# A change to a kernel

A Trainium2 kernel in Tile. Each change is traced through the code before it is run; then its result is given, and at the end why.

## The inputs

From the reference program:

~~~python
D_MODEL = 1024
BATCH = 1
SEQ = 1024
DEPTH = 2
N_META = 16
N_A_LAYERS = DEPTH // 2
N_B_LAYERS = DEPTH - N_A_LAYERS
POOL_WINDOWS = (2, 4, 8, 16)
N_POOL_GROUPS = len(POOL_WINDOWS)
POOL_GROUP_DIM = D_MODEL // N_POOL_GROUPS
HEAD_DIM = 64
N_Q_HEADS = D_MODEL // HEAD_DIM
N_KV_HEADS = max(1, N_Q_HEADS // 8)
GROUP = N_Q_HEADS // N_KV_HEADS
ATTN_DIM = N_Q_HEADS * HEAD_DIM
KV_DIM = N_KV_HEADS * HEAD_DIM
WINDOW = 128
BLOCK = 128
N_BUCKETS = 32
MAX_DISTANCE = 128
D_FF = (((8 * D_MODEL + 2) // 3 + 255) // 256) * 256
EPS = 1e-6
PAD_FRONT = (-N_META) % BLOCK
kernel_name = "yoco_pool_swa_sink_hybrid"
_drawn_inputs = setup_inputs
def setup_inputs(seed: int = 0) -> dict:
    key = jax.random.key(seed)
    ks = jax.random.split(key, 24)
    f32 = jnp.float32
    def nrm(k, shape, scale):
        return jax.random.normal(k, shape, f32) * scale
    def gain(k, shape):
        return jnp.ones(shape, f32) + 0.05 * jax.random.normal(k, shape, f32)
    return {
        "x": nrm(ks[0], (BATCH, SEQ, D_MODEL), 1.0),
        "meta_tokens": nrm(ks[1], (N_META, D_MODEL), 1.0),
        "norm_mix_pre": gain(ks[2], (DEPTH, D_MODEL)),
        "norm_mix_post": gain(ks[3], (DEPTH, D_MODEL)),
        "norm_ffn_pre": gain(ks[4], (DEPTH, D_MODEL)),
        "norm_ffn_post": gain(ks[5], (DEPTH, D_MODEL)),
        "pool_w": nrm(ks[6], (N_A_LAYERS, N_POOL_GROUPS, POOL_GROUP_DIM, POOL_GROUP_DIM), POOL_GROUP_DIM ** -0.5),
        "pool_scale": gain(ks[7], (N_A_LAYERS, D_MODEL)) + 0.05 * jax.random.normal(ks[8], (N_A_LAYERS, D_MODEL), f32),
        "kv_norm": gain(ks[9], (D_MODEL,)),
        "w_k": nrm(ks[10], (D_MODEL, KV_DIM), D_MODEL ** -0.5),
        "b_k": nrm(ks[11], (KV_DIM,), 0.02),
        "w_v": nrm(ks[12], (D_MODEL, KV_DIM), D_MODEL ** -0.5),
        "b_v": nrm(ks[13], (KV_DIM,), 0.02),
        "w_q": nrm(ks[14], (N_B_LAYERS, D_MODEL, ATTN_DIM), D_MODEL ** -0.5),
        "b_q": nrm(ks[15], (N_B_LAYERS, ATTN_DIM), 0.02),
        "w_o": nrm(ks[16], (N_B_LAYERS, ATTN_DIM, D_MODEL), ATTN_DIM ** -0.5),
        "b_o": nrm(ks[17], (N_B_LAYERS, D_MODEL), 0.02),
        "sinks": nrm(ks[18], (N_B_LAYERS, N_Q_HEADS), 0.5),
        "rel_bias": nrm(ks[19], (N_BUCKETS, N_Q_HEADS), 0.3),
        "w_gate_up": nrm(ks[20], (DEPTH, D_MODEL, 2 * D_FF), D_MODEL ** -0.5),
        "w_down": nrm(ks[21], (DEPTH, D_FF, D_MODEL), D_FF ** -0.5),
    }
def setup_inputs(seed=0):
    import zlib
    import numpy as np
    out = dict(_drawn_inputs(seed))
    spreads = {}
    factors = {'b_k': 44.238, 'b_q': 5.253, 'sinks': 8.0}
    for name, (base, spread) in spreads.items():
        noise = np.random.default_rng([zlib.crc32(name.encode()), seed]).standard_normal(out[name].shape)
        drawn = base * np.exp(spread * noise) if base else spread * noise
        out[name] = __import__('jax').numpy.asarray(drawn.astype(out[name].dtype))
    for name, factor in factors.items():
        out[name] = (out[name] * factor).astype(out[name].dtype)
    return out
~~~

## The kernel

This version passes the check below. Parts that the changes do not touch are left out, as marked.

~~~python
import math
from contextlib import ExitStack
import concourse.bass as bass
import concourse.tile as tile
from concourse import mybir
from concourse.masks import make_identity
from concourse._compat import with_exitstack
F32 = mybir.dt.float32
F32R = mybir.dt.float32r
AF = mybir.ActivationFunctionType
ALU = mybir.AluOpType
P = 128
D = 1024
NK = D // P
L = 1040
NMETA = 16
DFF = 2816
NF = DFF // P
NH = 16
EPS = 1e-6
NEG = -1.0e30
WINDOWS = (2, 4, 8, 16)
CA = ((0, 528, 264), (528, 512, 512))
CB = ((16, 512, 512), (528, 512, 512))
C3 = float(3.0 * 2.0 ** (-2.0 / 3.0))
LNA = float(math.log(2.0) / -3.0)
(V_PRE0, V_POST0, V_FPRE0, V_FPOST0, V_KV, V_PRE1, V_POST1, V_FPRE1, V_FPOST1,
 V_SCALE, V_BO, V_BQ) = (8 * i for i in range(12))
V_BK, V_BV, V_SINK, NV = 96, 97, 98, 114
EW = 368
E_FROM, E_TO = 112, 256
BW = 240
WARM = 38
BASES = (0, 240, 480, 720, 800)
SQ_BUFS = 3
TAIL_POOL = ((0, 2, 4, 6), (0, 2, 4, 6), (1, 4))
TAIL_SUMMED = (8, 0)
TAIL_LAG = (1, 5, 0)
TAIL_AHEAD = (0, 0, 1)
SQUARE_DVE = ((0, 1),)
LO_POOL = ((1, 1), (2, 1))
MBAND_ENG = 'vggg'
TAIL = (slice(0, 256), slice(256, 512))
Q_FIRST = (12, 12)
ON_DVE = ("S2", "A22")
AHEAD = 2
FILL = (0.6, 3.8, 0.4)
FILL_S = 2.0
FILL_0 = (2.0, 4.0)
@with_exitstack
def trunk(ctx, tc, x_tok, x_ch, w_gu, w_dn, w_qkv, w_o, w_pool, vecs, bias, band, mband, out):
    nc = tc.nc
    PSUM = bass.MemoryType.PSUM
    cnt = [0]
    def name(s):
        cnt[0] += 1
        return f"{s}_{cnt[0]}"
    def pool(nm, bufs, side="left", space=None):
        kw = {} if space is None else {"space": space}
        if space is None:
            kw["side"] = side
        return tc.tile_pool(name=nm, bufs=bufs, reuse_waits="tile", **kw)
    dram = ctx.enter_context(tc.tile_pool(name="dram", bufs=1, space=bass.MemoryType.DRAM))
# ... lines 64 to 69 left out
    nrp = ctx.enter_context(pool("nrp", 1))
    ctx.enter_context(tc.manual_schedule(engines={nc.tensor.engine}))
    xs, actd, held_d = {}, {}, {}
    for st in range(3):
        for c in range(2):
            xs[st, c] = dram.tile([P, NK, CA[c][1]], F32, name=f"xs{st}{c}")
    for layer, ch in enumerate((CA, CB)):
        for c in range(2):
            actd[layer, c] = dram.tile([P, NF, ch[c][1]], F32, name=f"act{layer}{c}")
        held_d[layer] = dram.tile([P, Q_FIRST[layer], 2, ch[0][1]], F32, name=f"held{layer}")
    vec = const.tile([P, NV], F32, name="vec")
    nc.sync.dma_start(vec, vecs)
    nvec = const.tile([P, NV], F32, name="nvec")
    nc.vector.tensor_scalar(nvec, vec, -1.0, None, op0=ALU.mult)
    ones = const.tile([P, P], F32, name="ones")
    nc.vector.memset(ones, 1.0 / D)
    ident = const.tile([P, P], F32, name="ident")
    make_identity(nc, ident)
    epsb = const.tile([P, 1], F32, name="epsb")
    nc.vector.memset(epsb, EPS)
    lnab = const.tile([P, 1], F32, name="lnab")
# ... lines 91 to 93 left out
    def step():
        try:
            passed.append(next(background[0]))
        except StopIteration:
            background.pop(0)
            passed.clear()
    def tick(k=1):
        for _ in range(k):
            if background:
                step()
    def drain(mark=None):
        while background and (mark is None or mark not in passed):
            step()
    def push(gen):
        background.append(gen)
        return gen
    def drain_to(gen):
        while any(g is gen for g in background):
            step()
    def lnexp_table(after):
        ld = nc.scalar.preload_act_table_set("natural_log_exp_and_others")
        if after is not None:
            tc.add_manual_dep(ld.ins, after.ins.name,
                              mybir.DependencyInfo(mybir.DependencyClass.NoSync, mybir.DependencyReason.DATA),
                              reason="table for the norm")
        return ld
    def banks_of(newbank, n, s):
        return [(newbank()[:, :s], slice(i, i + s)) for i in range(0, n, s)]
    def mm3(ps, wh, wl, xh, xl, first, last):
        for a, b, st, sp in ((wh, xh, first, False), (wh, xl, False, False), (wl, xh, False, last)):
            for t, sl in ps:
                nc.tensor.matmul(t, a, b[:, sl], start=st, stop=sp)
    def split(hi, lo, src, eng=None):
        nc.scalar.copy(hi, src)
        (eng or nc.vector).tensor_tensor(lo, src, hi.bitcast(F32), op=ALU.subtract)
    def load_w(src, gain=None, pl=None, tag="w8", eng=None):
        w = (pl or wp).tile([P, 2, 1024], F32R, tag=tag, name=name("w8"))
        raw = rawp.tile([P, 1024], F32, tag="raw", name=name("raw"))
        nc.sync.dma_start(raw, src)
        if gain is not None:
            k = gain.shape[-1]
            v = raw.rearrange("p (k n) -> p k n", k=k)
            nc.gpsimd.tensor_tensor(v, v, gain.unsqueeze(2).to_broadcast([P, k, 1024 // k]), op=ALU.mult)
        split(w[:, 0], w[:, 1], raw, eng or nc.gpsimd)
        return w
    def rstd(msrc, n, h, dst, after):
        l = tmp.tile([P, n], F32, tag="sq", name=name("l"), bufs=SQ_BUFS)
        with tc.issue_after(lnexp_table(after).ins):
            for m, sl in msrc:
                nc.scalar.activation(l[:, sl], m, AF.Ln, bias=epsb)
            nc.scalar.activation(l, l, AF.Exp, bias=lnab, scale=-0.5)
        for m, sl in msrc:
            nc.vector.scalar_tensor_tensor(out=h[:, sl], in0=m, scalar=EPS, in1=l[:, sl], op0=ALU.add, op1=ALU.mult)
        nc.vector.tensor_tensor(h, h, l, op=ALU.mult)
        nc.vector.scalar_tensor_tensor(out=dst, in0=h, scalar=-C3, in1=l, op0=ALU.add, op1=ALU.mult)
    def mean_bc(ps, src, first=True, last=True):
        for t, sl in ps:
            mi = nc.tensor.matmul(t, ones, src[:, sl], start=first, stop=last)
        return mi
    class Squares:
        def __init__(self, n, s, newbank, eng=None, summed=None):
            self.n, self.s, self.newbank, self.eng = n, s, newbank, eng
            self.summed = (NK if summed is None else summed) if eng is not None else 0
            self.acc = tmp.tile([P, n], F32, tag="acc", name=name("acc"))
            self.k, self.wait, self.ps = 0, [], None
        def add(self, src):
            if self.summed and self.k == 0:
                nc.scalar.activation(self.acc, src, AF.Square)
            else:
                q = tmp.tile([P, self.n], F32, tag="sq", name=name("sq"), bufs=SQ_BUFS)
                nc.scalar.activation(q, src, AF.Square)
                if self.k < self.summed:
                    self.eng.tensor_tensor(self.acc, self.acc, q, op=ALU.add)
                else:
                    self.wait.append((q, self.k))
# ... lines 169 to 171 left out
        def start(self):
            if self.ps is None:
                self.ps = banks_of(self.newbank, self.n, self.s)
                if self.summed:
                    self.mi = mean_bc(self.ps, self.acc, True, self.summed == NK)
        def pop(self):
            self.start()
            q, k = self.wait.pop(0)
            self.mi = mean_bc(self.ps, q, k == 0, k == NK - 1)
        def mean(self):
            self.start()
            while self.wait:
                self.pop()
            return self.ps, self.mi, self.acc
    def whole(hi, lo):
        return lambda m: (hi[:, m], lo[:, m])
    def halves(t0, t1):
        return lambda m: ((t0, t1)[m // 4][:, m % 4], (t0, t1)[m // 4][:, 4 + m % 4])
    def split_x(dst, m, src, gpre, hi_eng="a"):
        hi, lo = dst(m)
        if gpre is None:
            if hi_eng == "v":
                nc.vector.tensor_copy(hi, src)
            else:
                nc.scalar.copy(hi, src)
            nc.vector.tensor_tensor(lo, src, hi.bitcast(F32), op=ALU.subtract)
        else:
            g = vec[:, gpre + m:gpre + m + 1]
# ... lines 200 to 203 left out
            nc.vector.scalar_tensor_tensor(out=lo, in0=src, scalar=g, in1=hi.bitcast(F32),
                                           op0=ALU.mult, op1=ALU.subtract)
    def follow(ins, prev):
        if prev is not None:
            tc.add_manual_dep(ins.ins, prev.ins.name,
                              mybir.DependencyInfo(mybir.DependencyClass.NoSync, mybir.DependencyReason.DATA),
                              reason="order of the blocks")
    def post_norm(sq, lag, y, cols, gpost, xsrc, xdst, pre_nr=None, nr_out=None, dst=None, gpre=None,
# ... lines 212 to 215 left out
        ps, mi, h = sq.mean()
        R = nrp.tile([P, n], F32, tag="R", name=name("R"))
        if pre_nr is None:
            rstd(ps, n, h, R, mi)
        else:
# ... lines 221 to 223 left out
            mi = nc.vector.tensor_tensor(R, R, pn, op=ALU.mult)
            rstd([(R, slice(0, n))], n, h, R, mi)
            nc.vector.tensor_tensor(R, R, pn, op=ALU.mult)
        for _ in range(lag_r):
# ... lines 228 to 231 left out
        prev, xl, late = None, {}, []
        op = ALU.subtract if pre_nr is None else ALU.add
        pairs = [(k, k + 4) if comb else (2 * k, 2 * k + 1) for k in range(4)]
        sl = [slice(a, b + 1, b - a) for a, b in pairs]
        def finish(z):
            k, i = divmod(z, 2)
# ... lines 238 to 246 left out
            if nr_out is not None:
                sq2.add(x)
            if i:
                nc.sync.dma_start(xdst[:, sl[k], cols], xl[k])
# ... lines 251 to 253 left out
        for z in range(NK):
            k, i = divmod(z, 2)
            m = pairs[k][i]
            if i == 0:
                if res is None:
                    xl[k] = xlp.tile([P, 2, n], F32, tag="xl", name=name("xl"))
# ... lines 260 to 281 left out
    def combine(k, x, gpre, n, X, x0):
        n0 = x0.shape[-1]
        g1 = xlp.tile([P, 2, n0], F32, tag="xl", name=name("g1"))
        g0 = xlp.tile([P, 2, n0], F32, tag="xl", name=name("g0"))
# ... lines 286 to 292 left out
        def out(w, src):
            split(X[w][:, k], X[w][:, 4 + k], src)
        nc.vector.tensor_tensor(g0[:, 0], g1[:, 0], g0[:, 0], op=ALU.subtract)
        out("T1", g0[:, 0])
        nc.vector.tensor_tensor(g1[:, 0], g1[:, 1], g1[:, 0], op=ALU.subtract)
        out("T3", g1[:, 0])
        out("B22", g1[:, 1])
        nc.vector.tensor_tensor(g1[:, 1], g1[:, 1], g0[:, 0], op=ALU.subtract)
        out("T2", g1[:, 1])
        nc.vector.tensor_tensor(g0[:, 1], g0[:, 1], g1[:, 1], op=ALU.subtract)
        out("T4", g0[:, 1])
    def load_x(dst, src, n, gpre, hi_eng="a"):
        for m in range(NK):
            if m % 2 == 0:
                xl = xlp.tile([P, 2, n], F32, tag="xl", name=name("xl"))
                nc.sync.dma_start(xl, src[:, m:m + 2])
            split_x(dst, m, xl[:, m % 2], gpre, hi_eng)
            yield
    def newbig(n, dt=F32R):
        return big.tile([P, NK, n], dt, tag="big", name=name("big"))
    def nr_tile(store, c, n):
        def f():
            store[c] = nrp.tile([P, n], F32, tag=f"nr{c}", name=name("nr"))
            return store[c]
        return f
    def gate_up(layer, chunks, X, nr, bank, extra, before, finish):
# ... lines 319 to 321 left out
        ring = [wp.tile([P, 2, 2, 512], F32R, tag="w8", name=name("ring")) for _ in range(4)]
        slots = [t[:, i] for t in ring for i in range(2)]
        def sv(t):
            return t[:, :n0].rearrange("p (a b) -> p a b", a=ns)
        def prod(b, w, x, first):
            for k in range(4):
                for z, (i, j) in enumerate(((0, 0), (0, 1), (1, 0))):
                    for a in range(ns):
                        nc.tensor.matmul(b[:, a, :s], w[:, i, k * P:k * P + P], X[x][:, 4 * j + k, a * s:a * s + s],
                                         start=first and k == 0 and z == 0, stop=k == 3 and z == 2,
                                         skip_group_check=not first)
                if k % 2:
                    tick()
        def raw_block(q, k2):
            raw = rawp.tile([P, 1024], F32, tag="raw", name=name("raw"))
            nc.sync.dma_start(raw, w_gu[layer, q, k2])
            return raw
        def gate0(b, t):
            nc.vector.tensor_tensor(sv(t), b[:, :, :s], sv(nr[0]), op=ALU.mult)
            nc.scalar.activation(t, t, AF.Silu, scale=-1.0)
# ... lines 342 to 344 left out
        def fetch(q, k2):
            if q < NF:
                if q % 2 == 0:
                    held_raw[q, k2] = raw_block(q, k2)
                else:
                    held_raw[q, k2] = more[:, k2]
                    nc.sync.dma_start(more[:, k2], w_gu[layer, q, k2])
        def raws(q):
            Q = blocks[q]
            if Q.w is None:
                G, U = held_raw.pop((q, 0)), held_raw.pop((q, 1))
                s1, s2 = (tmp.tile([P, 512], F32, tag="sq", name=name(x), bufs=SQ_BUFS) for x in ("s1", "s2"))
                A11, A12, A21, A22 = G[:, :512], G[:, 512:], U[:, :512], U[:, 512:]
                v(s1, A21, A22, op=ALU.add)
                v(A21, A11, A21, op=ALU.subtract)
                v(s2, A22, A21, op=ALU.subtract)
                Q.w = {"A11": A11, "A12": A12, "A22": A22, "S1": s1, "S2": s2, "S3": A21}
            return Q.w
        def operand(q, what):
            src = what() if callable(what) else raws(q)["S2" if what == "S4" else what]
            w = slots[count[0] % len(slots)]
            count[0] += 1
            split(w[:, 0], w[:, 1], src, nc.vector if what in ON_DVE else nc.gpsimd)
            if what == "S2":
                v(src, raws(q)["A12"], src, op=ALU.subtract)
            if what == ("A12" if q >= nfirst else "S2"):
                fetch(q + 2, 0)
            elif what == "A22":
                fetch(q + 2, 1)
            return w
        v = nc.vector.tensor_tensor
        count = [0]
        def run(jobs):
            ready = []
            for t, (_, _, job) in enumerate(jobs):
                while len(ready) < min(len(jobs), t + len(slots) - 1):
                    q, what, _ = jobs[len(ready)]
                    ready.append(operand(q, what))
                job(ready[t])
        def first(qs):
            jobs = []
            def p1(q):
                def job(w):
                    Q = blocks[q] = Block()
                    Q.b = bank()
                    prod(Q.b, w, "B11", True)
                    Q.s1 = tmp.tile([P, n0], F32, tag="tmp", name=name("s1"))
                    nc.scalar.copy(sv(Q.s1), Q.b[:, :, :s])
                    nc.sync.dma_start(held_d[layer][:, q, 0], Q.s1)
                return job
            def p2(q):
                def job(w):
                    Q = blocks[q]
                    prod(Q.b, w, "B21", False)
                    if q == 0:
                        finish()
                    t0 = tmp.tile([P, n0], F32, tag="tmp", name=name("t0"))
                    gate0(Q.b, t0)
                    nc.sync.dma_start(held_d[layer][:, q, 1], t0)
                return job
# ... lines 405 to 410 left out
            def weights(t):
                if t % 2 == 0:
                    pair[0] = rawp.tile([P, 2, 512], F32, tag="raw", name=name("raw"))
                    for i in range(2):
                        q, half, _ = jobs[t + i]
                        nc.sync.dma_start(pair[0][:, i], w_gu[layer, q, 0, :, 512 * half:512 * half + 512])
                return pair[0][:, t % 2]
            return [(q, lambda t=t: weights(t), job) for t, (q, half, job) in enumerate(jobs)]
        def steps(q):
            Q = blocks[q] = Block()
            Q.w, full = None, q >= Q_FIRST[layer]
            def held():
                Q.st = xlp.tile([P, 2, n0], F32, tag="xl", name=name("st"))
                Q.s1, Q.t0 = Q.st[:, 0], Q.st[:, 1]
            def p6(w):
                if not full:
                    held()
                    nc.sync.dma_start(Q.st, held_d[layer][:, q])
                Q.u2 = tmp.tile([P, n0], F32, tag="acc", name=name("u2"))
                Q.u3 = tmp.tile([P, n0], F32, tag="tmp", name=name("u3"))
                Q.b2 = bank()
                prod(Q.b2, w, "T2", True)
                v(sv(Q.u2), Q.b2[:, :, :s], sv(Q.s1), op=ALU.add)
            def p1(w):
                held()
                Q.b1 = bank()
                prod(Q.b1, w, "B11", True)
                nc.scalar.copy(sv(Q.s1), Q.b1[:, :, :s])
            def p2(w):
                prod(Q.b1, w, "B21", False)
                gate0(Q.b1, Q.t0)
            def p5(w):
                Q.b3 = bank()
                prod(Q.b3, w, "T1", True)
                v(sv(Q.u3), Q.b3[:, :, :s], sv(Q.u3), op=ALU.add)
            def p7(w):
                prod(Q.b2, w, "T3", False)
                v(sv(Q.u3), Q.b2[:, :, :s], sv(Q.s1), op=ALU.add)
            def p4(w):
                prod(Q.b2, w, "T4", False)
                v(sv(Q.s1), Q.b2[:, :, :s], sv(Q.s1), op=ALU.add)
                v(Q.s1, Q.s1, Q.t0, op=ALU.mult)
                nc.sync.dma_start(ad[0][:, q], Q.s1)
            def p3(w):
                prod(Q.b3, w, "B22", False)
                v(sv(Q.u2), Q.b3[:, :, :s], sv(Q.u2), op=ALU.add)
                t1, a1 = Q.u2[:, :n1], Q.u3[:, :n1]
                nc.gpsimd.tensor_tensor(t1, t1, nr[1], op=ALU.mult)
                nc.scalar.activation(t1, t1, AF.Silu, scale=-1.0)
                v(a1, a1, t1, op=ALU.mult)
                nc.sync.dma_start(ad[1][:, q], a1)
# ... lines 462 to 472 left out
        more = wp.tile([P, 2, 1024], F32, tag="w8", name=name("more"))
# ... lines 474 to 485 left out
    def down(layer, chunks, passes, newd, wd, a2, ar, done):
        z = [0]
        def wt():
            z[0] += 1
            return (wd if z[0] % 3 == 0 else wp).tile([P, 2, 1024], F32R, tag="w8", name=name("w8"))
        for c, cols, ms, late, latek in passes:
# ... lines 492 to 494 left out
            def mm(m, k):
                if m not in held:
                    held[m] = banks_of(newd, n, s)
                a, w = kept[k]
                o = (m - ms[0]) * P
                mm3(held[m], w[:, 0, o:o + P], w[:, 1, o:o + P], a[:, 0], a[:, 1], k == 0, k == NF - 1)
            for k in range(NF):
                nw = len(ms) * P
                w = wt()
                raw = rawp.tile([P, nw], F32, tag="raw", name=name("raw"))
                nc.sync.dma_start(raw, w_dn[layer, k * P:(k + 1) * P, ms[0] * P:ms[0] * P + nw])
                split(w[:, 0, :nw], w[:, 1, :nw], raw, nc.gpsimd)
                a = a2.tile([P, 2, n], F32R, tag="a2", name=name("a2"))
                at = ar.tile([P, n], F32, tag="ar", name=name("ar"))
# ... lines 509 to 523 left out
    def newbank():
        return cur["bank"]()
    y1p = pool("y1A", 1, "right")
    y1pool = y1p.__enter__()
    with pool("y0A", 1, "right") as y0pool, pool("wdA", 2, "right") as wd, pool("actA", 2) as actp, \
            pool("ppaA", 4, space=PSUM) as ppa, pool("ppdA", 4, space=PSUM) as ppd:
        def newa():
            return ppa.tile([P, 512], F32, tag="a", name=name("a"))
        def newd():
            return ppd.tile([P, 512], F32, tag="d", name=name("d"))
        cur["bank"] = newd
        lnexp_table(None)
        warm = newa()
        for i in range(WARM):
            nc.tensor.matmul(warm[:, :P], ones, ones, start=True, stop=True)
        E = actp.tile([P, 4, EW], F32R, tag="act", name="E")
        nb = 4 * (E_TO - E_FROM)
        first = y0pool.tile([P, nb + 2048], F32, tag="y", name="first")
        Ef = first[:, :nb].rearrange("p (g n) -> p g n", g=4)
        xtb = first[:, nb:].rearrange("p (i n) -> p i n", i=2)
        nc.gpsimd.memset(E.bitcast(F32), 0.0)
        E0 = xlp.tile([P, 4, BW], F32R, tag="xl", name="E0")
        nc.vector.memset(E0.bitcast(F32), 0.0)
        xta = y1pool.tile([P, 4, 1024], F32, tag="y", name="xta")
        M, xb, xt, ph, plo = [], {}, {}, {}, {}
        def token_load(i, h):
            k = 2 * i + h
            t0 = BASES[i] - NMETA + P * h
            xt[i, h] = raw = xta[:, k % 6] if k % 6 < 4 else xtb[:, k % 6 - 4]
            if t0 < 0:
                nc.vector.memset(raw[:NMETA], 0.0)
                nc.sync.dma_start(raw[NMETA:], x_tok[:P - NMETA, :])
            else:
                nc.sync.dma_start(raw, x_tok[t0:t0 + P, :])
        def token_block(i, h):
            xb[i, h] = (wd if i == 0 else wp).tile([P, 2, 1024], F32R, tag="w8", name=name("xr"))
            hi, lo = xb[i, h][:, 0], xb[i, h][:, 1]
            raw = xt[i, h]
            sc = const.tile([P, 4], F32, tag="sc", name=name("sc"), bufs=4)
            if (i, h) in SQUARE_DVE:
                nc.vector.tensor_tensor_reduce(out=hi, in0=raw, in1=raw, scale=1.0, scalar=0.0, op0=ALU.mult,
                                               op1=ALU.add, accum_out=sc[:, 0:1])
            else:
                nc.scalar.activation(hi, raw, AF.Square, accum_out=sc[:, 0:1])
            nc.vector.tensor_scalar(sc[:, 1:2], sc[:, 0:1], 1.0 / D, EPS, op0=ALU.mult, op1=ALU.add)
            nc.scalar.activation(sc[:, 2:3], sc[:, 1:2], AF.Ln)
            nc.scalar.activation(sc[:, 2:3], sc[:, 2:3], AF.Exp, bias=lnab, scale=-0.5)
            nc.vector.tensor_tensor(sc[:, 1:2], sc[:, 1:2], sc[:, 2:3], op=ALU.mult)
            nc.vector.tensor_tensor(sc[:, 1:2], sc[:, 1:2], sc[:, 2:3], op=ALU.mult)
            nc.vector.scalar_tensor_tensor(out=sc[:, 3:4], in0=sc[:, 1:2], scalar=-C3, in1=sc[:, 2:3],
                                           op0=ALU.add, op1=ALU.mult)
            if (i, h) in LO_POOL:
                nc.vector.tensor_scalar(raw, raw, sc[:, 3:4], None, op0=ALU.mult)
# ... lines 577 to 579 left out
            nc.vector.scalar_tensor_tensor(out=lo, in0=raw, scalar=sc[:, 3:4], in1=hi.bitcast(F32),
                                           op0=ALU.mult, op1=ALU.subtract)
        def band_window(i, ticks=False):
            o0, o1 = BASES[i], BASES[i] + BW
            if i == 4:
                o0 += BW - (o1 - BASES[i - 1] - BW)
            for cb in range(NK):
                g, cs = cb // 2, slice(cb * P, (cb + 1) * P)
                ps = newd()[:, :BW]
                terms = []
# ... lines 590 to 592 left out
                if i == 0:
                    x0 = xb[0, 0]
                    terms += [(x0[:32, 0, cs], M[g][:, 0]), (x0[:32, 1, cs], M[g][:, 0]), (x0[:32, 0, cs], M[g][:, 1])]
                for z, (a, b) in enumerate(terms):
                    nc.tensor.matmul(ps, a, b, start=z == 0, stop=z == len(terms) - 1)
                for c in range(2):
                    a, b = max(o0, CA[c][0]), min(o1, CA[c][0] + CA[c][1])
                    if a < b:
                        sl = slice(a - CA[c][0], b - CA[c][0])
                        split(ph[c][:, cb, sl], plo[c][:, cb, sl], ps[:, a - BASES[i]:b - BASES[i]])
                if ticks:
                    tick()
        def pool_linear(c, ph, plo, y, wps, sq):
            _, n, s = CA[c]
            for m in range(NK):
                g, nb = m // 2, m % 2
                ps = banks_of(newa, n, s)
                for kc in range(2):
                    o = ((g % 2) * 2 + kc) * 256 + nb * P
                    w = wps[g // 2]
                    mm3(ps, w[:, 0, o:o + P], w[:, 1, o:o + P], ph[:, 2 * g + kc], plo[:, 2 * g + kc],
                        kc == 0, kc == 1)
                for t, sl in ps:
                    nc.scalar.activation(y[:, m, sl], t, AF.Copy, scale=vec[:, V_SCALE + m:V_SCALE + m + 1])
                sq.add(y[:, m])
                tick()
        for h in range(2):
            token_load(0, h)
        nc.sync.dma_start(Ef, band)
        for q in range(2):
            mf = xlp.tile([32, 2, 2, BW], F32, tag="xl", name=name("mf"))
            nc.sync.dma_start(mf, mband[:, 2 * q:2 * q + 2])
            for g in range(2):
                mr = tmp.tile([32, 2, BW], F32R, tag=("tmp", "acc")[q], name=name("mr"))
# ... lines 627 to 654 left out
        y0 = y0pool.tile([P, NK, 528], F32, tag="y", name="yp0")
        sq = Squares(528, 264, newa, nc.gpsimd)
        pool_linear(0, ph[0], plo[0], y0, wps, sq)
        X = {"B11": newbig(528), "B21": newbig(528)}
        chain[0] = push(post_norm(sq, 4, y0, slice(0, 528), V_POST0, x_ch[:, :, 0:528], xs[0, 0], None,
                                  nr_tile(nr, 0, 528), halves(X["B11"], X["B21"]), V_FPRE0, bank2=newbank, lag_r=5,
                                  lag2=12, hi_eng="v"))
        band_window(3, True)
        band_window(4, True)
        y1 = y1pool.tile([P, NK, 512], F32, tag="y", name="yp1")
# ... lines 665 to 668 left out
    with pool("x2A", 1, "right") as p2, pool("x1A", 1, "right") as p1, pool("x3A", 1, "right") as p3, \
            pool("pguA", 4, space=PSUM) as pgu:
        def bank_a():
            return pgu.tile([P, 2, 512], F32, tag="g", name=name("g"))
        cur["bank"] = lambda: bank_a()[:, 0]
        for t, pl in (("T2", p2), ("T1", p1), ("T3", p3)):
            X[t] = pl.tile([P, NK, 528], F32R, tag="x", name=name(t))
        X["B22"], X["T4"] = newbig(528), newbig(528)
        chain[1] = push(post_norm(sq, 4, y1, slice(0, 512), V_POST0, x_ch[:, :, 528:], xs[0, 1], None,
                                  nr_tile(nr, 1, 512), None, V_FPRE0, pace=4, comb=(X, xs[0, 0])))
        gate_up(0, CA, X, nr, bank_a, lambda: y1pool.tile([P, 4096], F32R, tag="y", name="extra"),
                lambda: None, lambda: drain_to(chain[0]))
    y1p.__exit__(None, None, None)
    with pool("arA", 3, "right") as ar, pool("a2A", 4, "right") as a2, pool("wdA2", 2, "right") as wd, \
            pool("pdnA", 8, space=PSUM) as pdn:
        def newd():
            return pdn.tile([P, 512], F32, tag="d", name=name("d"))
        cur["bank"] = newd
        def done_a(c, cols, ms, held):
            n = CA[c][1]
# ... lines 689 to 697 left out
            for m in ms:
                for i, (t, sl) in enumerate(held[m]):
                    if (m + i) % 2:
                        nc.vector.tensor_copy(y[:, m, sl], t)
                    else:
                        nc.scalar.copy(y[:, m, sl], t)
            for m in ms:
                sqa[c].add(y[:, m])
            if c == 0 and ms[-1] == NK - 1:
                xa[0] = (newbig(n), newbig(n))
                chain[2] = push(post_norm(sqa[0], 1, y, slice(0, n), V_FPOST0, xs[0, 0], xs[1, 0], nr[0],
                                          nr_tile(nra, 0, n), whole(*xa[0]), lag2=100, pace=2))
        down(0, CA, ((0, slice(0, 528), range(4), 0, 1), (0, slice(0, 528), range(4, 8), 0, 1),
                     (1, slice(0, 512), range(8), 2, 3)), newd, wd, a2, ar, done_a)
        drain("x")
    wpb = []
    with pool("wdB", 2, "right") as wd, pool("wpb", 1, "right") as wpb_, pool("att", 2) as att, pool("pp_mm", 3, space=PSUM) as pp_mm, pool("pp_o", 1, space=PSUM) as pp_o, \
# ... lines 715 to 717 left out
        def bank(tag):
            return banks[tag].tile([P, 512], F32, tag=tag, name=name(tag))
        def spare(z):
            return wpb[0] if z else wp
        def newmm():
            return bank("mm")
        def newt():
            return bank("t")
        cur["bank"] = newt
        sqa[1].newbank = newmm
        background.append(post_norm(sqa[1], 2, ya_ffn[1], slice(0, 512), V_FPOST0, xs[0, 1], xs[1, 1], nr[1],
                                    nr_tile(nra, 1, 512), lag2=6))
        KK = big.tile([P, 2, 2, L], F32R, tag="big", name="KK")
        V = att.tile([P, 2, 2, 6 * P], F32R, tag="V", name="V", bufs=1)
        w_order = []
        def w_load():
            if w_order:
                src, g = w_order.pop(0)
                w_ahead.append(load_w(src, None if g is None else vec[:, g:g + NK], wd))
        def w_next():
            w = w_ahead.pop(0)
            w_load()
            return w
        def kv_evac(c, which, i, ps):
            t0, n, s = CA[c]
            sl = slice(i * s, (i + 1) * s)
            gsl = slice(t0 + i * s, t0 + (i + 1) * s)
            if which == 0:
                t = tmp.tile([P, s], F32, tag="tmp", name=name("kt"))
                nc.vector.tensor_tensor(t, ps, nra[c][:, sl], op=ALU.mult)
                nc.vector.tensor_scalar(t, t, nvec[:, V_BK:V_BK + 1], 0.125, op0=ALU.add, op1=ALU.mult)
                for kv in range(2):
                    src = t[64 * kv:64 * kv + 64]
                    own = KK[64 * kv:64 * kv + 64, kv, 0, gsl]
                    nc.scalar.copy(own, src)
                    nc.scalar.copy(KK[64 - 64 * kv:128 - 64 * kv, kv, 0, gsl], src)
                    for q in range(2):
                        nc.vector.tensor_tensor(KK[64 * q:64 * q + 64, kv, 1, gsl], src, own.bitcast(F32),
                                                op=ALU.subtract)
            else:
                if i == 0:
                    vts[c] = att.tile([P, n], F32, tag="vt", name=name("vt"), bufs=1)
                vT = vts[c]
                nc.vector.tensor_tensor(vT[:, sl], ps, nra[c][:, sl], op=ALU.mult)
                nc.scalar.activation(vT[:, sl], vT[:, sl], AF.Identity, scale=-1.0, bias=vec[:, V_BV:V_BV + 1])
        def kv_proj(c):
            t0, n, s = CA[c]
            hi, lo = xa[c]
            held = []
            for which in range(2):
                w = kvw[c, which] if c == 0 else w_next()
                for i in range(n // s):
                    sl = slice(i * s, (i + 1) * s)
                    ps = bank("s" if c == 0 and which == 0 else "mm")[:, :s]
                    for k in range(NK):
                        mm3([(ps, slice(0, s))], w[:, 0, k * P:(k + 1) * P], w[:, 1, k * P:(k + 1) * P],
                            hi[:, k, sl], lo[:, k, sl], k == 0, k == NK - 1)
                        if c == 0 and (2 * which + i, k) == (1, 1):
                            drain_to(chain[2])
                        if k % 4 == 3 and k < NK - 1:
                            yield 12 * s * 0.00042
                    held.append((c, which, i, ps))
                    while held and c in nra:
                        kv_evac(*held.pop(0))
                    yield 12 * s * 0.00042
        vts = {}
        def v_block(c, j):
            a = 0 if j == 0 else NMETA + P * (j - 1)
            rows = NMETA if j == 0 else P
            r = 64 + P * (j % 5)
            ps = bank("t")
            nc.tensor.transpose(ps[:rows, :P], vts[c][:, a - CA[c][0]:a - CA[c][0] + rows], ident)
            pv = ps[:rows, :P].rearrange("p (k d) -> p k d", k=2)
            hv = V[:rows, :, 0, r:r + 64]
            nc.scalar.copy(hv, pv)
            nc.vector.tensor_tensor(V[:rows, :, 1, r:r + 64], pv, hv.bitcast(F32), op=ALU.subtract)
        units = [(c, hg) for c in range(2) for hg in range(4)]
        nu = len(units)
        qs, os_, ya, bs, st, sqo = {}, {}, {}, {}, {}, {}
        def q_proj(u):
            c, hg = units[u]
            hi, lo = xa[c]
            o = NMETA if c == 0 else 0
            sl = slice(o, o + 512)
            q = None
            for j in range(2):
                w = w_next()
                ps = bank("mm")
                for k in range(NK):
                    mm3([(ps, slice(0, 512))], w[:, 0, k * P:(k + 1) * P], w[:, 1, k * P:(k + 1) * P], hi[:, k, sl],
                        lo[:, k, sl], k == 0, k == NK - 1)
                    if k % 2 and k < NK - 1:
                        yield 1.28
                t = tmp.tile([P, 512], F32, tag="tmp", name=name("qt"))
                nc.vector.tensor_tensor(t, ps, nra[c][:, sl], op=ALU.mult)
                if q is None:
                    qs[u] = q = spare(u in (2, 4, 6)).tile([P, 4, 512], F32R, tag="w8", name=name("qs"))
                m = 2 * hg + j
                for e in range(2):
                    hs, ls = slice(64 * e, 64 * e + 64), slice(64 - 64 * e, 128 - 64 * e)
                    nb = nvec[hs, V_BQ + m:V_BQ + m + 1]
                    nc.scalar.activation(q[hs, 2 * j + e], t[hs], AF.Identity, bias=nb)
                    nc.vector.scalar_tensor_tensor(out=q[ls, 2 * j + e], in0=t[hs], scalar=nb,
                                                   in1=q[hs, 2 * j + e].bitcast(F32), op0=ALU.add, op1=ALU.subtract)
                yield 1.28
        def o_proj(u):
            c, hg = units[u]
            if hg == 0:
                ya[c] = newbig(512, F32)
            o, y = os_[u], ya[c]
            if hg == 3:
                sqo[c] = Squares(512, 512, newmm, nc.vector)
            for half in range(2):
                w = w_next()
                for i in range(4):
                    m = 4 * half + i
                    ps = bank("mm")
                    for j in range(2):
                        ws = slice((4 * j + i) * P, (4 * j + i + 1) * P)
                        mm3([(ps, slice(0, 512))], w[:, 0, ws], w[:, 1, ws], o[:, 0, j], o[:, 1, j], j == 0, j == 1)
                    if hg == 0:
                        nc.scalar.activation(y[:, m], ps, AF.Identity, bias=vec[:, V_BO + m:V_BO + m + 1])
                    else:
                        nc.vector.tensor_tensor(y[:, m], ps, y[:, m], op=ALU.add)
                    if hg == 3:
                        sqo[c].add(y[:, m])
                    yield 1.28
            if u == 3:
                background.append(post_norm(sqo[0], 2, ya[0], slice(0, 512), V_POST1, *res[0], None,
                                            nr_tile(nr, 0, 512), lag2=20))
        def window(blk):
            u, b = divmod(blk, 4)
            c, hg = units[u]
            g = 4 * c + b
            q0 = NMETA + P * g
            w0, nw = (0, 144) if g == 0 else (q0 - P, 256)
            return u, b, c, hg, g, w0, nw
        def scores(blk):
            u, b, c, hg, g, w0, nw = window(blk)
            kv = hg // 2
            q, bt = qs[u], bs[u]
            p = att.tile([P, 4, 257], F32, tag="p", name=name("p"), bufs=AHEAD + 1)
            sm = att.tile([P, 3, 4], F32, tag="sm", name=name("sm"), bufs=4)
            nm, su, ri = (sm[:, i] for i in range(3))
            nsk = nvec[:, V_SINK + 4 * hg:V_SINK + 4 * hg + 4]
            nc.scalar.copy(p[:, :, nw], nsk)
            for j in range(2):
                ps = bank("s")
                for e in range(2):
                    hd = 2 * j + e
                    for hl in range(2):
                        nc.tensor.matmul(ps[:, 256 * e:256 * e + nw], q[:, hd, P * b:P * b + P],
                                         KK[:, kv, hl, w0:w0 + nw], start=hl == 0, stop=hl == 1)
                for e in range(2):
                    hd = 2 * j + e
                    nc.vector.tensor_tensor_reduce(out=p[:, hd, :nw], in0=ps[:, 256 * e:256 * e + nw],
                                                   in1=bt[:, hd, 256 - nw:], scale=-1.0,
                                                   scalar=nsk[:, hd:hd + 1], op0=ALU.add, op1=ALU.min,
                                                   accum_out=nm[:, hd:hd + 1])
            for hd in range(4):
                nc.scalar.activation(p[:, hd, :nw + 1], p[:, hd, :nw + 1], AF.Exp, bias=nm[:, hd:hd + 1], scale=-1.0,
                                     accum_out=su[:, hd:hd + 1])
            nc.vector.reciprocal(ri, su)
            st[blk] = [p, ri]
        def diagonal(blk):
            dg = tmp.tile([P, 4, P], F32, tag="sq", name=name("dg"), bufs=SQ_BUFS)
            for hd in range(4):
                nc.scalar.activation(dg[:, hd], ident, AF.Copy, scale=st[blk][1][:, hd:hd + 1])
            st[blk][1] = dg
        def probs_t(blk):
            u, b, c, hg, g, w0, nw = window(blk)
            p, dg = st.pop(blk)
            pT = (wpb[0] if wpb else wp).tile([P, 2, 2, 512], F32R, tag="pT" if wpb else "w8", name=name("pT"))
            for k, (r, o) in enumerate(((nw - P, 0), (P, nw - P))):
                ps = bank("t")
                for i, hd in enumerate((0, 2, 1, 3)):
                    nc.tensor.matmul(ps[:r, i * P:(i + 1) * P], p[:, hd, o:o + r], dg[:, hd], start=True, stop=True)
                split(pT[:r, 0, k], pT[:r, 1, k], ps[:r])
            st[blk] = pT
        def weighted(blk):
            u, b, c, hg, g, w0, nw = window(blk)
            kv = hg // 2
            pT = st.pop(blk)
            po = bank("o")
            i = 0
            for k in range(2):
                r = (nw - P, P)[k]
                vb = (g + k) % 5
                for e in range(2):
                    vo = 64 + P * vb if e == 0 else P * vb
                    es_ = slice(256 * e, 256 * e + 256)
                    for vh, ph_ in ((0, 0), (0, 1), (1, 0)):
                        nc.tensor.matmul(po[:, :256], V[:r, kv, vh, vo:vo + P], pT[:r, ph_, k, es_],
                                         start=i == 0, stop=i == 11)
                        i += 1
            if b == 0:
                os_[u] = spare(u == 7).tile([P, 2, 2, 512], F32R, tag="w8", name=name("oT"))
            o = os_[u]
            pv = po[:, :256].rearrange("p (j t) -> p j t", j=2)
            hv = o[:, 0, :, P * b:P * b + P]
            nc.scalar.copy(hv, pv)
            nc.vector.tensor_tensor(o[:, 1, :, P * b:P * b + P], pv, hv.bitcast(F32), op=ALU.subtract)
        res = [(xs[1, 0][:, :, NMETA:], xs[2, 0][:, :, NMETA:]), (xs[1, 1], xs[2, 1])]
        fillers = []
        credit = [0.0]
        def fill(t):
            credit[0] += t
            while credit[0] > 0 and fillers:
                try:
                    credit[0] -= next(fillers[0])
                    tick()
                except StopIteration:
                    fillers.pop(0)
            credit[0] = min(credit[0], 0.0)
        def bias_load(u):
            bs[u] = att.tile([P, 4, 256], F32, tag="bias", name=name("bias"))
            hg = units[u][1]
            nc.sync.dma_start(bs[u], bias[:, 4 * hg:4 * hg + 4, :])
        bias_load(0)
        bias_load(1)
        order = {0: ("q1", "q2"), 1: ("q3", "o0"), 2: ("k1", "q4", "o1"), 3: ("q5", "o2"), 4: ("q6", "o3"),
                 5: ("q7", "o4"), 6: ("o5",), 7: ("o6",)}
        for f in [f for u in range(nu) for f in order[u]] + ["o7"]:
            hg = units[int(f[1])][1]
            for i in range(2):
                w_order.append({"q": (w_qkv[2 * hg + i], V_PRE1), "o": (w_o[2 * hg + i], None),
                                "k": (w_qkv[8 + i], V_KV)}[f[0]])
        w_load()
        def first_v():
            for hl in range(2):
                nc.gpsimd.memset(V[:, :, hl].rearrange("p k (a b) -> p k a b", b=P)[:, :, :, 0:64].bitcast(F32), 0.0)
            for j, t in enumerate(q_proj(0)):
                if 0 < j < 6:
                    v_block(0, j - 1)
                yield t
        fillers += [kv_proj(0), first_v()]
        fill(1000)
        fillers.append(q_proj(1))
        fill(FILL_0[0])
        scores(0)
        fill(FILL_0[1])
# ... lines 959 to 962 left out
        for u in range(nu):
            for b in range(4):
# ... lines 965 to 977 left out
                if blk == 28:
                    drain()
                    X = {"B11": newbig(512), "B21": newbig(512)}
# ... lines 981 to 996 left out
    with pool("x2B", 1, "right") as p2, pool("x1B", 1, "right") as p1, pool("x3B", 1, "right") as p3, \
            pool("x4B", 1, "right") as p4, pool("pguB", 8, space=PSUM) as pgu:
        def bank_b():
            return pgu.tile([P, 1, 512], F32, tag="g", name=name("g"))
        cur["bank"] = lambda: bank_b()[:, 0]
        for t, pl in (("T2", p2), ("T1", p1), ("T3", p3), ("T4", p4)):
            X[t] = pl.tile([P, NK, 512], F32R, tag="x", name=name(t))
        X["B22"] = newbig(512)
        sqo[1].newbank = newbank
        chain[1] = push(post_norm(sqo[1], 2, ya[1], slice(0, 512), V_POST1, *res[1], None, nr_tile(nr, 1, 512),
                                  None, V_FPRE1, bank2=newbank, pace=4, comb=(X, res[0][1])))
        gate_up(1, CB, X, nr, bank_b, lambda: newbig(512).rearrange("p a b -> p (a b)"),
                lambda: None, lambda: None)
    with pool("arB", 3, "right") as ar, pool("a2B", 4, "right") as a2, pool("wdB2", 2, "right") as wd, \
            pool("pdnB", 8, space=PSUM) as pdn:
        def newd():
            return pdn.tile([P, 512], F32, tag="d", name=name("d"))
        cur["bank"] = newd
        yb, rx, sqb = {}, {}, {}
        def done_b(c, cols, ms, held):
# ... lines 1017 to 1021 left out
            parts = (cols,) if c == 0 else TAIL
            for j, part in enumerate(parts):
                i, n = c + j, part.stop - part.start
                if i not in sqb:
                    sqb[i] = Squares(n, n, newbank, nc.vector if i < 2 else nc.gpsimd, (8, 4, 4)[i])
                for m in ms:
# ... lines 1028 to 1030 left out
                    else:
                        nc.scalar.copy(y[:, m, part], t[:, part])
                    sqb[i].add(y[:, m, part])
                if ms[-1] == NK - 1:
                    background.append(post_norm(sqb[i], TAIL_LAG[i], y, part, V_FPOST1, None, o, nr[c], res=rx[c],
                                                on_pool=TAIL_POOL[i], ahead=TAIL_AHEAD[i]))
            if c and ms[-1] == NK - 1:
                drain()
        down(1, CB, ((0, slice(0, 512), range(8), 0, 1), (1, slice(0, 512), range(4), 0, 1),
                     (1, slice(0, 512), range(4, 8), 0, 1)), newd, wd, a2, ar, done_b)
        drain()
def _bucket(d):
    if d < 16:
        return d
    v = math.log(d / 16.0) / math.log(8.0) * 16.0
    return min(31, 16 + int(v))
def _shape_constants():
    import numpy as np
    band = np.zeros((P, 4, E_TO - E_FROM), np.float32)
    mband = np.zeros((32, 4, 2, BW), np.float32)
    for gi, w in enumerate(WINDOWS):
        for t in range(P):
            x = P + t - NMETA - E_FROM
            band[t, gi, x:x + w] = -1.0 / w
            band[t, gi, x] += 1.0
        more = np.zeros((32, BW), np.float64)
# ... lines 1057 to 1065 left out
def kernel(**inputs):
# ... lines 1067 to 1069 left out
    I = {k: np.asarray(v) for k, v in inputs.items()}
    c = np.ascontiguousarray
    hs = np.concatenate([I["meta_tokens"], I["x"][0]], axis=0)
    band, mband = _shape_constants()
    def col(v):
        return v.reshape(-1, P).T
    vecs = np.concatenate(
        [col(I["norm_mix_pre"][0]), col(I["norm_mix_post"][0]), col(I["norm_ffn_pre"][0]), col(I["norm_ffn_post"][0]),
         col(I["kv_norm"]), col(I["norm_mix_pre"][1]), col(I["norm_mix_post"][1]), col(I["norm_ffn_pre"][1]),
         col(I["norm_ffn_post"][1]), col(I["pool_scale"][0]), col(I["b_o"][0]), col(I["b_q"][0]),
         col(I["b_k"]), col(I["b_v"]), np.tile(I["sinks"][0][None, :], (P, 1))], axis=1)
    def kblocks(w):
        n = w.shape[1] // P
        return c(w.reshape(NK, P, n, P).transpose(2, 1, 0, 3).reshape(n, P, NK * P))
# ... lines 1084 to 1090 left out
    bk = np.array([_bucket(int(v)) for v in range(P)])[np.clip(d, 0, P - 1)]
    bias = np.where(ok[:, None, :], I["rel_bias"][bk].transpose(0, 2, 1), np.float32(NEG))
    arrays = {
        "x_tok": hs, "x_ch": hs.T.reshape(NK, P, L).transpose(1, 0, 2), "w_gu": w_gu, "w_dn": I["w_down"],
        "w_qkv": w_qkv, "w_o": w_o, "w_pool": w_pool, "vecs": vecs, "bias": bias, "band": band,
        "mband": mband,
    }
    arrays = {k: c(v, dtype=np.float32) for k, v in arrays.items()}
    nc = _bacc.Bacc("TRN2", target_bir_lowering=False, num_devices=1)
    args = [nc.dram_tensor(k, v.shape, mybir.dt.from_np(v.dtype), kind="ExternalInput").ap() for k, v in arrays.items()]
    args.append(nc.dram_tensor("out", (P, NK, 1024), F32, kind="ExternalOutput").ap())
# ... lines 1102 to 1107 left out
~~~

## The check

Each version is built for the chip and then run in the instruction-level simulator with its race detector on. The run must end, and the outputs must be finite and agree with the reference within bounds. A version can fail by a data race, a semaphore race, a deadlock, NaN or inf, wrong values, a read of memory that it has not written, or a refusal by the build. The simulator fills memory that was never written with NaN and refuses most reads of bytes that still belong to an earlier tile. Tile gives a tile its slot at its first write; tiles of one tag take their slots in the order in which the code first writes them, while other ready work may be reordered; a deadlock over slots is found when the kernel is built. The race detector takes semaphore waits and drains, with what follows from them, as order. Queue order serves between TensorE's matmuls and transposes, except in the row-tile case below; on another engine it does not order a compute instruction's write after an earlier compute instruction's read, whatever the distance. It also counts as data races, when nothing orders them, two engines on one PSUM bank and 32-partition quadrant, reads included; two matmuls from different row tiles of one tiling mode into one bank and quadrant; and two Pool instructions in which different Q7 cores both read or both write the same 16 partitions, the cores being counted from each operand's start partition. A wait on an engine's compute instruction covers its earlier compute instructions. Most reads of SBUF or PSUM bytes last written under another tensor's name are refused, padding included.

## Change 1, to the kernel above

~~~diff
--- before.py
+++ after.py
@@ -813,12 +813,10 @@
                 if q is None:
                     qs[u] = q = spare(u in (2, 4, 6)).tile([P, 4, 512], F32R, tag="w8", name=name("qs"))
                 m = 2 * hg + j
-                for e in range(2):
-                    hs, ls = slice(64 * e, 64 * e + 64), slice(64 - 64 * e, 128 - 64 * e)
-                    nb = nvec[hs, V_BQ + m:V_BQ + m + 1]
-                    nc.scalar.activation(q[hs, 2 * j + e], t[hs], AF.Identity, bias=nb)
-                    nc.vector.scalar_tensor_tensor(out=q[ls, 2 * j + e], in0=t[hs], scalar=nb,
-                                                   in1=q[hs, 2 * j + e].bitcast(F32), op0=ALU.add, op1=ALU.subtract)
+                nb = nvec[:, V_BQ + m:V_BQ + m + 1]
+                nc.scalar.activation(q[:, j], t, AF.Identity, bias=nb)
+                nc.vector.scalar_tensor_tensor(out=q[:, 2 + j], in0=t, scalar=nb, in1=q[:, j].bitcast(F32),
+                                               op0=ALU.add, op1=ALU.subtract)
                 yield 1.28
         def o_proj(u):
             c, hg = units[u]
@@ -861,16 +859,17 @@
             nm, su, ri = (sm[:, i] for i in range(3))
             nsk = nvec[:, V_SINK + 4 * hg:V_SINK + 4 * hg + 4]
             nc.scalar.copy(p[:, :, nw], nsk)
+            se = [bank("s"), bank("s")]
             for j in range(2):
-                ps = bank("s")
+                for z, (ql, kl) in enumerate(((0, 0), (0, 1), (1, 0))):
+                    for e in range(2):
+                        hs = slice(64 * e, 64 * e + 64)
+                        nc.tensor.matmul(se[e][:, 256 * j:256 * j + nw], q[hs, 2 * ql + j, P * b:P * b + P],
+                                         KK[hs, kv, kl, w0:w0 + nw], start=z == 0, stop=z == 2)
+            for j in range(2):
                 for e in range(2):
                     hd = 2 * j + e
-                    for hl in range(2):
-                        nc.tensor.matmul(ps[:, 256 * e:256 * e + nw], q[:, hd, P * b:P * b + P],
-                                         KK[:, kv, hl, w0:w0 + nw], start=hl == 0, stop=hl == 1)
-                for e in range(2):
-                    hd = 2 * j + e
-                    nc.vector.tensor_tensor_reduce(out=p[:, hd, :nw], in0=ps[:, 256 * e:256 * e + nw],
+                    nc.vector.tensor_tensor_reduce(out=p[:, hd, :nw], in0=se[e][:, 256 * j:256 * j + nw],
                                                    in1=bt[:, hd, 256 - nw:], scale=-1.0,
                                                    scalar=nsk[:, hd:hd + 1], op0=ALU.add, op1=ALU.min,
                                                    accum_out=nm[:, hd:hd + 1])
~~~

### Trace

1. The hunks.
- Hunk 1 (`q_proj`): the `e` loop goes. One ScalarE Identity writes `q[:, j]` (hi) and one VectorE `scalar_tensor_tensor` writes `q[:, 2 + j]` (lo), both on 128 partitions. It touches `q` ([P, 4, 512] F32R, tag "w8"), `t` and `nvec`.
- Hunk 2 (`scores`): both "s" banks are taken up front as `se`. Each head gets three 64-partition matmuls into `se[e][:, 256 * j:256 * j + nw]`, and all twelve are written before the four `tensor_tensor_reduce`, which now read `se[e]`. It touches PSUM tag "s", `q`, `KK` and `p`.

2. New layout of `q`. Before, slot `2j+e` held head e's hi on partitions `hs` and its lo on `ls`. Now slots 0 and 1 hold hi for j = 0, 1 and slots 2 and 3 hold lo. Partitions 0-63 are head `2j` and partitions 64-127 are head `2j+1`, as `t` delivers them. The bias column `V_BQ + m` runs from 88 (hg 0, j 0) to 95 (hg 3, j 1), below `V_BK` = 96, and its rows match those of `t`. The two trips of j write all four slots on all partitions and all 512 columns. Among the printed lines only `scores` reads `qs[u]`, through `q, bt = qs[u], bs[u]`.

3. Operand legality in hunk 1. `t`, `nb` and `q[:, j]` all start at partition 0, so the VectorE instruction has both SBUF inputs in one quadrant. The output dtype is F32R, written by the same two engines through the same bitcast read. `q[:, j]` is written by ScalarE and read by VectorE under one name, a dependency Tile tracks on the tile. The removed lines carried only such dependencies and the new pair has the same ones. The first write of `q` is still the ScalarE instruction at j = 0, so the first-write order in tag "w8" stands.

4. Does `KK[hs, kv, kl]` hold what the matmul needs? `kv_evac` writes hi to `own = KK[64 * kv:64 * kv + 64, kv, 0, gsl]` and copies it to the other half with `KK[64 - 64 * kv:128 - 64 * kv, kv, 0, gsl]`. The loop `for q in range(2)` writes lo to both halves. So `KK[0:64]` and `KK[64:128]` each hold hi at index 0 and lo at index 1, for both kv. The columns read are `w0:w0 + nw`: 0:144 for g = 0, 528:784 for g = 4 (q0 = 528, so w0 = 400 and the range is 400:656; the first figure was wrong), and 784:1040 for g = 7 (q0 = 912). All lie within L = 1040, and the column slice is unchanged by the diff.

5. The terms. For j = 0, e = 1: z = 0 is `q[64:128, 0]` by `KK[64:128, kv, 0]` (hi·hi), z = 1 is slot 0 by index 1 (hi·lo), and z = 2 is slot `2*1+0` = 2 by index 0 (lo·hi). For j = 1 the slots are 1, 1, 3. The old form contracted [hi; lo] against [Khi; Khi] and [Klo; Klo], four terms. The new form drops lo·lo. `mm3` omits the same product, which is second order in the F32R rounding residual. Is it still small with `b_k` scaled by 44.238? That gives a bias spread near 0.88 against projected keys of order 1, so keys stay of order 1 before the factor 0.125. The dropped term stays a residual squared relative to the score. The exact bounds of the check are not printed.

6. Shapes of the new matmuls. `lhsT` is [64, 128], `rhs` is [64, nw], and the output is [128, nw] with nw = 144 or 256. Both operands start at the same partition, 0 for e = 0 and 64 for e = 1. The Trainium skill, "TensorE: Matmul & The Clock Gate", states that the row tile position must match the operands' start partition, at 0, 32, 64 or 96. Both starts qualify. The outputs span columns 0:256 and 256:512 at most, inside one 512-column bank.

7. Do two row tiles write one bank? e = 0 is the row tile at partition 0 and e = 1 the one at 64, and queue order does not hold across row tiles. Row tile 0 writes only `se[0]` and row tile 64 only `se[1]`. These are two `bank("s")` tiles, both first written at j = 0, z = 0 and both read only after the loop, so they are live together and sit in different banks. Across blocks: could `se[1]` of block n+1 land in the bank that `se[0]` of block n used? If it does, its first write waits for the release of that tile, which follows the VectorE reads, which waited on those matmuls. That is a semaphore chain, so it is ordered. The neighbouring full-array matmuls from `fill` go to the "mm", "t" and "o" tags. `kv_proj(0)` uses "s" tiles, whose reuse again passes through the VectorE read in `kv_evac`.

8. The written bits. In `se[0]` the sequence is: j = 0 start, add, add on columns 0:nw, then j = 1 start, add, add on 256:256+nw. The Trainium skill, "PSUM — Partial Sum Buffer", states that a first matmul clears the bits of the whole bank but not the data. The j = 1 start comes after `stop=z == 2` of j = 0 in the same row tile, so it finds no open group, and j = 0's sums remain readable. Groups that interleave (e = 0 and e = 1) are in different banks. For nw = 144, columns 144:256 are never written, and `in0` stops at `256 * j + nw`.

9. The reads. `hd = 2 * j + e` reads `se[e]` at `256 * j`, which holds head `2j+e`, matching `bt[:, hd]` and `nsk[:, hd]`. All twelve matmuls are traced before the first reduce, so no matmul writes either tile after a read. Each reduce depends on the tile's writers through Tile's bank tracking. Only VectorE reads these banks.

10. Slots of tag "s". Two tiles must now be live at once. With one slot, `se[1]`'s first write would wait for `se[0]`'s release, which needs later matmuls of the manually ordered TensorE queue: a deadlock. The line that defines this pool is left out (lines 715 to 717). The printed lines bound it: `kv_proj(0)` takes two "s" banks (528 // 264 = 2). It starts the second, reaches `drain_to(chain[2])` at `(1, 1)`, and evacuates only when `c in nra`. That placement fits two banks held together but does not prove it, since the point where `nra[0]` is set is not printed. `pp_mm` has 3 banks and `pp_o` 1, which leaves 4 for "s" and "t". The new code needs two slots and takes two tiles per block, as many as before.

11. Weighing. No fault is certain on the printed lines. The riskiest new access is the pair of matmuls from row tiles 0 and 64, closed by `se = [bank("s"), bank("s")]` with `se[e]` as the output. The remaining possibilities, in the order they would be met, are a single "s" slot (deadlock at build), a race report across row tiles, and a tolerance miss from the dropped lo·lo term. The forecast is that this version passes.

Verdict before the run: it passes the check (chance of passing: 80 in 100).

### Result

The version passed the check.

## Why change 1 passed

A near version failed with a data race:

~~~text
PsumBankConflict: PSUM bank conflict (core 0): PE WRITE(s_789_8731) and the earlier PE WRITE(s_789_8731) both use PSUM bank 4, partitions 0-31, and nothing orders them: the earlier instruction is PE instruction #5821 and engine PE is only synchronized with PE instructions through #5780. PSUM collision: two Tensor Engine matmuls from different row tiles (stationary operands at SBUF partitions 0 and 64, tiling mode 64x128) write the same PSUM bank quadrant (partitions 0-127 and 0-127) without ordering. The PE array runs different row tiles of one tiling mode concurrently; on trn2 this is NRT error 1004 (PSUM_COLLISION) at 4 or more fp32 columns per matmul and silently wrong sums at 1-2 columns [cut]
~~~

From that version to this one:

~~~diff
--- before.py
+++ after.py
@@ -860,14 +860,15 @@
             nsk = nvec[:, V_SINK + 4 * hg:V_SINK + 4 * hg + 4]
             nc.scalar.copy(p[:, :, nw], nsk)
+            se = [bank("s"), bank("s")]
             for j in range(2):
-                ps = bank("s")
-                for e in range(2):
-                    hs = slice(64 * e, 64 * e + 64)
-                    for z, (ql, kl) in enumerate(((0, 0), (0, 1), (1, 0))):
-                        nc.tensor.matmul(ps[:, 256 * e:256 * e + nw], q[hs, 2 * ql + j, P * b:P * b + P],
+                for z, (ql, kl) in enumerate(((0, 0), (0, 1), (1, 0))):
+                    for e in range(2):
+                        hs = slice(64 * e, 64 * e + 64)
+                        nc.tensor.matmul(se[e][:, 256 * j:256 * j + nw], q[hs, 2 * ql + j, P * b:P * b + P],
                                          KK[hs, kv, kl, w0:w0 + nw], start=z == 0, stop=z == 2)
+            for j in range(2):
                 for e in range(2):
                     hd = 2 * j + e
-                    nc.vector.tensor_tensor_reduce(out=p[:, hd, :nw], in0=ps[:, 256 * e:256 * e + nw],
+                    nc.vector.tensor_tensor_reduce(out=p[:, hd, :nw], in0=se[e][:, 256 * j:256 * j + nw],
                                                    in1=bt[:, hd, 256 - nw:], scale=-1.0,
                                                    scalar=nsk[:, hd:hd + 1], op0=ALU.add, op1=ALU.min,
~~~

The change turns each score matmul into a 64-partition contraction on `q[hs, 2 * ql + j, ...]` and `KK[hs, kv, kl, ...]`, so e = 0 runs in the row tile at partition 0 and e = 1 in the one at 64. The deciding rule is in the Trainium skill, "PSUM — Partial Sum Buffer": different row tiles may not access one PSUM bank at the same time, and software must keep them apart. The message states the same.

The near version kept `ps = bank("s")` inside the `j` loop and wrote `ps[:, 256 * e:256 * e + nw]`, so both row tiles wrote one tile. The message names `s_789_8731` twice, in bank 4, with stationary operands at partitions 0 and 64; likely the first e = 1 matmul against an e = 0 one. Disjoint columns do not help.

The original kernel had that same `ps` layout, protected by full 128-partition operands `q[:, hd, ...]`, for which queue order serves.

This version holds through `se = [bank("s"), bank("s")]` and the output `se[e]`: one bank for each row tile. Within a bank, the j = 1 start follows the j = 0 stop and clears bits, not data. Both halves of `KK` hold hi and lo, and the dropped lo·lo product is the one `mm3` also omits. On a chip: not run.

The trace in hindsight. Step 7 decided it: "Row tile 0 writes only `se[0]` and row tile 64 only `se[1]`", the point on which the near version failed. One detail of step 7 is false: it counts the "o" tag among the matmuls that come from `fill`, but `bank("o")` is taken only in `weighted`, which is not a filler. The conclusion of the step does not depend on it. Step 4 replaced its own slip "528:784 for g = 4" with 400:656, which recounts: q0 = 16 + 512 = 528, w0 = 400. Step 10 rested on the left-out pool line for tag "s"; the build found no deadlock, so at least two slots exist. Step 5 lacked the bounds of the check; the run shows that dropping lo·lo stays within them on these inputs.

To carry over. When a change cuts a matmul's contraction to a partition slice that starts at 0 in one instruction and at 64 in another, in one tiling mode, check that each row tile writes its own PSUM tile or that a wait or an explicit drain orders the two, since unordered writes to different columns of one bank and quadrant still collide. Then check that the tag has slots for all tiles now live together.
